# A change to a kernel

A Trainium2 kernel in Tile. Each change is traced through the code before it is run; then its result is given, and at the end why.

## The inputs

From the reference program:

~~~python
D_MODEL = 1024
BATCH = 1
SEQ = 512
DEPTH = 2
GRID_W = 64
CTX_LEN = 256
HEAD_DIM = 64
ROPE_BASE = 10000.0
EPS = 1e-6
NEG_INF = -1e30
Q_BLOCK = 128
MLA_HEADS = 8
MLA_NOPE = 64
MLA_ROPE = 32
MLA_V = 64
MLA_Q_RANK = 256
MLA_KV_RANK = 128
MLA_IN = MLA_Q_RANK + MLA_KV_RANK + MLA_ROPE
NA_HEADS = 8
NA_KR_MAX = 8
NA_KC = 16
NA_CB = 16
NA_KB = 2 * NA_KC
SWA_HEADS = 16
SWA_KV_HEADS = 2
SWA_WINDOW = 128
SWA_BLOCK = 128
D_FF = (-(-8 * D_MODEL // 3) + 255) // 256 * 256
EVEN_IN = MLA_IN + 3 * NA_HEADS * HEAD_DIM
EVEN_OUT = MLA_HEADS * MLA_V + NA_HEADS * HEAD_DIM
ODD_IN = (SWA_HEADS + 2 * SWA_KV_HEADS) * HEAD_DIM
ODD_OUT = SWA_HEADS * HEAD_DIM
N_EVEN = (DEPTH + 1) // 2
N_ODD = DEPTH // 2
kernel_name = 'hybrid_mla_natten_swa_dit'
_drawn_inputs = setup_inputs
def setup_inputs(seed: int = 0) -> dict:
    key = jax.random.key(seed)
    ks = jax.random.split(key, 20)
    nrm = jax.random.normal
    f32 = jnp.float32
    return {
        'x': nrm(ks[0], (BATCH, SEQ, D_MODEL), f32),
        'c': nrm(ks[1], (BATCH, D_MODEL), f32),
        'ctx': nrm(ks[2], (BATCH, CTX_LEN, D_MODEL), f32),
        'c_ctx': nrm(ks[3], (D_MODEL,), f32),
        'mod_w': nrm(ks[4], (DEPTH, D_MODEL, 6 * D_MODEL), f32) * (0.5 * D_MODEL ** -0.5),
        'mod_b': nrm(ks[5], (DEPTH, 6 * D_MODEL), f32) * 0.02,
        'even_w_in': nrm(ks[6], (N_EVEN, D_MODEL, EVEN_IN), f32) * D_MODEL ** -0.5,
        'mla_q_norm': 1.0 + 0.02 * nrm(ks[7], (N_EVEN, MLA_Q_RANK), f32),
        'mla_kv_norm': 1.0 + 0.02 * nrm(ks[8], (N_EVEN, MLA_KV_RANK), f32),
        'mla_w_q_up': nrm(ks[9], (N_EVEN, MLA_Q_RANK, MLA_HEADS * (MLA_NOPE + MLA_ROPE)), f32) * MLA_Q_RANK ** -0.5,
        'mla_w_uk': nrm(ks[10], (N_EVEN, MLA_HEADS, MLA_KV_RANK, MLA_NOPE), f32) * MLA_NOPE ** -0.5,
        'mla_w_uv': nrm(ks[11], (N_EVEN, MLA_HEADS, MLA_KV_RANK, MLA_V), f32) * MLA_KV_RANK ** -0.5,
        'na_rel_bias': 0.2 * nrm(ks[12], (N_EVEN, NA_HEADS, 2 * NA_KR_MAX - 1, 2 * NA_KC - 1), f32),
        'even_w_out': nrm(ks[13], (N_EVEN, EVEN_OUT, D_MODEL), f32) * EVEN_OUT ** -0.5,
        'odd_w_in': nrm(ks[14], (N_ODD, D_MODEL, ODD_IN), f32) * D_MODEL ** -0.5,
        'swa_sinks': nrm(ks[15], (N_ODD, SWA_HEADS), f32),
        'odd_w_out': nrm(ks[16], (N_ODD, ODD_OUT, D_MODEL), f32) * ODD_OUT ** -0.5,
        'ffn_w_gate_up': nrm(ks[17], (DEPTH, D_MODEL, 2 * D_FF), f32) * D_MODEL ** -0.5,
        'ffn_w_down': nrm(ks[18], (DEPTH, D_FF, D_MODEL), f32) * D_FF ** -0.5,
        'final_norm': 1.0 + 0.02 * nrm(ks[19], (D_MODEL,), f32),
    }
def setup_inputs(seed=0):
    import zlib
    import numpy as np
    out = dict(_drawn_inputs(seed))
    spreads = {}
    factors = {'mla_q_norm': 8.0,
     'mla_kv_norm': 8.0,
     'na_rel_bias': 8.0,
     'swa_sinks': 28.791,
     'final_norm': 8.108}
    for name, (base, spread) in spreads.items():
        noise = np.random.default_rng([zlib.crc32(name.encode()), seed]).standard_normal(out[name].shape)
        drawn = base * np.exp(spread * noise) if base else spread * noise
        out[name] = jnp.asarray(drawn.astype(out[name].dtype))
    for name, factor in factors.items():
        out[name] = (out[name] * factor).astype(out[name].dtype)
    return out
~~~

## The kernel

This version passes the check below.

~~~python
from collections import deque
from contextlib import ExitStack
import numpy as np
import concourse.bass as bass
from concourse import mybir
from concourse._compat import with_exitstack
F32 = mybir.dt.float32
F32R = mybir.dt.float32r
AF = mybir.ActivationFunctionType
ALU = mybir.AluOpType
AX = mybir.AxisListType
P = 128
D = 1024
KT = D // P
NL = 512
NX = 256
NT = NL + NX
GW = 64
CB = 16
NBLK = 4
EPS = 1e-6
BIG = -1e30
NFF = 22
CHUNKS = ((0, 6), (6, 6), (12, 5), (17, 5))
MLA_SCALE = 96.0 ** -0.5
LOWEST = -3.0e38
LATS = slice(0, NL)
CTXS = slice(NL, NT)
BUFS = dict(b=27, raw=4, st=12, wr=3, wh=3, wl=3, p=5, ph=4, pl=4, sm=12, nb=3)
PBUFS = dict(s=3, t=2, o=1, d=2)
LAG = 1
BG = ((0, 0.5, 1, 2, 0), 4, 2)
STEPS = ((3, 5, 4, 5), 2, 2)
HALVES = (slice(0, 256), slice(256, 512))
SWAP8 = [(i // 16) * 16 + (i % 16 + 8) % 16 for i in range(32)]
SWAP16 = [(i + 16) % 32 for i in range(32)]
def span(n):
    return max(0, n - 1), min(NBLK, n + 2)
@with_exitstack
def hybrid_kernel(ctx: ExitStack, tc, I, out):
    nc = tc.nc
    sb = ctx.enter_context(tc.tile_pool(name="sb", bufs=1))
    ps = ctx.enter_context(tc.tile_pool(name="ps", bufs=1, space=bass.MemoryType.PSUM))
    dr = ctx.enter_context(tc.tile_pool(name="dr", bufs=1, space=bass.MemoryType.DRAM))
    count = [0]
    def T(tag, shape, dt=F32):
        count[0] += 1
        return sb.tile(shape, dt, tag=tag, name=f"{tag}_{count[0]}", bufs=BUFS.get(tag, 1))
    def B(dt=F32, tag="b"):
        return T(tag, [P, NT], dt)
    def PS(tag):
        count[0] += 1
        return ps.tile([P, 512], F32, tag=tag, name=f"ps{tag}_{count[0]}", bufs=PBUFS[tag])
    ring = [0]
    def PG():
        ring[0] += 1
        return PS("stsdtsd"[ring[0] % 7])
    def dma(o, i):
        return nc.sync.dma_start(f(o), f(i))
    V, S, G, PE = nc.vector, nc.scalar, nc.gpsimd, nc.tensor
    def f(ap):
        return ap.bitcast(F32) if ap.dtype == F32R else ap
    def const(name, shape, dt=F32):
        t = T(name if dt is F32 else "nb", shape, F32)
        dma(t, I[name])
        if dt is F32:
            return t
        r = T(name + "_r", shape, dt)
        S.copy(r, t)
        return r
    cond = T("cond", [P, 2, D])
    for v in range(2):
        G.dma_start(cond[:, v, :], I["cond"][v].partition_broadcast(P))
    X = [B() for _ in range(KT)]
    for k in range(KT):
        dma(X[k][:, LATS], I["xc"][k, :, LATS])
    modb = const("modb", [P, 96])
    ident_r = const("ident", [P, P], F32R)
    ident = f(ident_r)
    eps = T("eps", [P, 1])
    V.memset(eps, EPS)
    ones = T("ones", [P, P])
    V.memset(ones, 1.0)
    zeros = T("zeros", [P, 1])
    G.memset(zeros, 0.0)
    for v in range(2):
        S.activation(cond[:, v, :], cond[:, v, :], AF.Silu)
    raw, MOD = {}, {}
    def mod_tile(l, comp, m, vecs):
        w = T("wr", [P, D])
        dma(w, I["mod_w"][l * 48 + comp * 8 + m])
        for v in vecs:
            if m == 0:
                raw[l, comp, v] = T("raw", [P, 8]), T(f"mod{l}{comp}{v}", [P, 8])
            r, t = (x[:, m : m + 1] for x in raw[l, comp, v])
            junk = T("pl", [P, D], mybir.dt.bfloat16)
            V.tensor_tensor_reduce(out=junk, in0=w, in1=cond[:, v, :], op0=ALU.mult, op1=ALU.add, scale=1.0, scalar=0.0,
                                   accum_out=r)
            at = l * 48 + comp * 8 + m
            V.scalar_tensor_tensor(t, r, 1.0 if comp in (1, 4) else 0.0, modb[:, at : at + 1],
                                   op0=ALU.add, op1=ALU.add)
            MOD[l, comp, v, m] = t
            yield
    def all_mods():
        for comp in (2, 4, 3, 5):
            for m in range(KT):
                yield from mod_tile(0, comp, m, (0, 1))
        for comp in (1, 0):
            for m in range(KT):
                yield from mod_tile(1, comp, m, (0, 1))
        for comp in (2, 4, 3, 5):
            for m in range(KT):
                yield from mod_tile(1, comp, m, (0,))
    mods = all_mods()
    def bg(n=1):
        for _ in range(n):
            next(mods, None)
    def need(l, comp):
        while (l, comp, 0 if l else 1, KT - 1) not in MOD:
            bg()
    def load_w(src, kt, m, eng=None):
        r = T("wr", [P, kt * m])
        dma(r, src)
        h = T("wh", [P, kt, m], F32R)
        hf = h.rearrange("p k m -> p (k m)")
        S.copy(hf, r)
        lo = T("wl", [P, kt, m], F32R)
        (eng or V).tensor_tensor(lo.rearrange("p k m -> p (k m)"), r, f(hf), op=ALU.subtract)
        return h, lo
    def mm3(outs, w, mov, first=True, last=True):
        wh, wl = w
        n = len(mov)
        for o, c in outs:
            for k, (mh, ml) in enumerate(mov):
                PE.matmul(o, wh[:, k], mh[:, c], start=first and k == 0, stop=False)
                PE.matmul(o, wh[:, k], ml[:, c], start=False, stop=False)
                PE.matmul(o, wl[:, k], mh[:, c], start=False, stop=last and k == n - 1)
    def banks(cols, get, rows=P):
        return [(get()[:rows, : c.stop - c.start], c) for c in cols]
    def PQ():
        return PS("d")
    outs = [0, None]
    def PO():
        outs[0] += 1
        return outs[1][:, HALVES[outs[0] % 2]]
    def split(src, eng=None, dst=None):
        p, n = src.shape
        h, lo = dst or (B(F32R), B(F32R))
        S.copy(h[:p, :n], src)
        (eng or V).tensor_tensor(lo[:p, :n], src, f(h[:p, :n]), op=ALU.subtract)
        return h, lo
    def rstd(srcs, nfeat, c, r, get=PQ, tag="p"):
        n = c.stop - c.start
        acc = B(tag=tag)
        S.activation(acc[:, :n], srcs[0][:, c], AF.Square)
        for s in srcs[1:]:
            t = B(tag=tag)
            S.activation(t[:, :n], s[:, c], AF.Square)
            V.tensor_tensor(acc[:, :n], acc[:, :n], t[:, :n], op=ALU.add)
        m, d = n // P, get()
        col, diag = T("sm", [P, 6, 2]), B(tag=tag)
        col = col.rearrange("p a b -> p (a b)")[:, :m]
        for i in range(m):
            PE.matmul(d[:, i : i + 1], acc[:, i * P : (i + 1) * P], ones[:, :1], start=True, stop=True)
        S.activation(col, d[:, :m], AF.Sqrt, bias=eps, scale=1.0 / nfeat)
        V.reciprocal(col, col)
        V.tensor_tensor(diag[:, :n].rearrange("p (a b) -> p a b", b=P), ident.unsqueeze(1).to_broadcast([P, m, P]),
                        col.unsqueeze(2).to_broadcast([P, m, P]), op=ALU.mult)
        for i in range(0, n, 512):
            w = min(512, n - i)
            d = get()
            PE.matmul(d[:, :w], ones, diag[:, i : i + w], start=True, stop=True)
            S.copy(r[:, c.start + i : c.start + i + w], d[:, :w])
    def modulate(dst, src, k, r, l, comp, v, c):
        t = B(tag="p")
        h, lo = dst
        sc, sh = MOD[l, comp + 1, v, k], MOD[l, comp, v, k]
        V.scalar_tensor_tensor(t[:, c], src[:, c], sc, r[:, c], op0=ALU.mult, op1=ALU.mult)
        S.activation(h[:, c], t[:, c], AF.Identity, bias=sh, scale=1.0)
        V.scalar_tensor_tensor(lo[:, c], t[:, c], sh, f(h[:, c]), op0=ALU.add, op1=ALU.subtract)
    def normed(src, l, comp, streams, get):
        r = B()
        res = [(B(F32R), B(F32R)) for _ in range(KT)]
        for c, v in streams:
            rstd(src, D, c, r, get)
            for k in range(KT):
                modulate(res[k], src[k], k, r, l, comp, v, c)
        return res
    def rope(dst, src, tabs, swap, scale=1.0, tag="b"):
        p = src.shape[0]
        x, y = B(tag=tag), B(tag=tag)
        S.activation(x[:p, LATS], src, AF.Copy, scale=scale)
        V.stream_shuffle(y[:p, LATS], x[:p, LATS], mask=swap)
        G.tensor_tensor(x[:p, LATS], x[:p, LATS], tabs[:p, 0, :], op=ALU.mult)
        G.tensor_tensor(y[:p, LATS], y[:p, LATS], tabs[:p, 1, :], op=ALU.mult)
        G.tensor_tensor(dst, x[:p, LATS], y[:p, LATS], op=ALU.add)
    def put_v(v, kt, src):
        n = src.shape[1]
        d = v[:, kt * P : (kt + n) * P].rearrange("p (t x) -> p t x", x=P)
        S.copy(d[:, :, :64], src)
        V.tensor_tensor(d[:, :, 64:], src, f(d[:, :, :64]), op=ALU.subtract)
    def finish_pair(po, dn, nq):
        rc, hl = T("sm", [P, 6, 2]), T("sm", [P, 6, 4], F32R)
        h, lo = (hl.rearrange("p q (s x) -> p q s x", x=2)[:, :nq, :, x] for x in range(2))
        V.reciprocal(rc[:, :nq], dn[:, :nq])
        V.tensor_copy(h, rc[:, :nq])
        V.tensor_tensor(lo, rc[:, :nq], f(h), op=ALU.subtract)
        rows = B(F32R, "p")
        for q0, n in ((0, 4), (4, 2))[: 1 if nq == 4 else 2]:
            c = slice(q0 * P, (q0 + n) * P)
            d = PS("t")
            for i in range(n):
                PE.matmul(d[:4, i * P : (i + 1) * P], hl[:, q0 + i, :], ident_r, start=True, stop=True)
            S.copy(rows[:4, c], d[:4, : n * P])
            d = PS("t")
            PE.matmul(d[:, : n * P], sel, rows[:4, c], start=True, stop=True)
            V.tensor_tensor(po[:, c], po[:, c], d[:, : n * P], op=ALU.mult)
    def turned(blocks):
        n = len(blocks) * P
        o = PS("t")
        for i, b in enumerate(blocks):
            PE.transpose(o[:, i * P : (i + 1) * P], b, ident)
        h, lo = T("ph", [P, 512], F32R), T("pl", [P, 512], F32R)
        S.copy(h[:, :n], o[:, :n])
        V.tensor_tensor(lo[:, :n], o[:, :n], f(h[:, :n]), op=ALU.subtract)
        return h, lo
    def weighted(o, v, ps_qk, qtiles):
        kts = sorted({kt for _, kt in ps_qk}, key=lambda kt: (kt < 4, kt))
        qtiles = list(qtiles)
        units, cur = [], []
        for kt in kts:
            qs = [q for q in qtiles if (q, kt) in ps_qk]
            if len(cur) + len(qs) > 4:
                units.append(cur)
                cur = []
            cur += [(kt, q) for q in qs]
        units.append(cur)
        for u in units:
            h, lo = turned([ps_qk[q, kt] for kt, q in u])
            i = 0
            while i < len(u):
                kt = u[i][0]
                n = sum(1 for x in u if x[0] == kt)
                c = slice((u[i][1] - qtiles[0]) * P, (u[i][1] - qtiles[0] + n) * P)
                w = v[:, kt * P : (kt + 1) * P]
                PE.matmul(o[:, c], w, h[:, i * P : (i + n) * P], start=kt == kts[0], stop=False)
                PE.matmul(o[:, c], w, lo[:, i * P : (i + n) * P], start=False, stop=kt == kts[-1])
                i += n
    def gather_out(side, o, dst):
        n = dst.shape[1]
        t = T("pl", [P, 512])
        a, b = 64 * side, 64 - 64 * side
        S.copy(t[a : a + 64, :n], o[b : b + 64, :n])
        V.tensor_tensor(dst[a : a + 64], o[a : a + 64, :n], t[a : a + 64, :n], op=ALU.add)
    def exps(p, c, nm, dn):
        S.activation(p[:, c], p[:, c], AF.Exp, bias=nm, scale=-1.0, accum_out=dn)
    def take(p, c, s, bias, start, nm):
        V.tensor_tensor_reduce(out=p[:, c], in0=s, in1=bias, op0=ALU.add, op1=ALU.min, scale=-1.0, scalar=start,
                               accum_out=nm)
    def latent_job(qs, side, scores, v, reach, bias, start, dn, mx, dst):
        sc = PS("s")
        for i, n in enumerate(qs):
            scores(sc[:, i * NX : (i + 1) * NX], n, CTXS)
        blocks = {}
        for i, n in enumerate(qs):
            a, z = reach(n)
            w = (z - a) * P
            s = PS("s")[:, :w]
            scores(s, n, slice(a * P, z * P))
            p = B(tag="p")
            take(p, slice(w, w + NX), sc[:, i * NX : (i + 1) * NX], zeros.to_broadcast([P, NX]), start, mx(n))
            take(p, slice(0, w), s, bias(n), mx(n), mx(n))
            exps(p, slice(0, w + NX), mx(n), dn(n))
            for j, kt in enumerate([*range(a, z), 4, 5]):
                blocks[n, kt] = p[:, j * P : (j + 1) * P]
        yield
        o = PO()
        weighted(o, v, blocks, qs)
        gather_out(side, o, dst)
    def context_job(side, scores, v, dn, mx, dst):
        sc = PS("s")
        p = B(tag="p")
        blocks = {}
        for i in range(2):
            c = slice(i * NX, (i + 1) * NX)
            scores(sc[:, c], 4 + i, CTXS)
            take(p, c, sc[:, c], zeros.to_broadcast([P, NX]), -LOWEST, mx(4 + i))
            exps(p, c, mx(4 + i), dn(4 + i))
            for j in range(2):
                blocks[i, 4 + j] = p[:, i * NX + j * P : i * NX + (j + 1) * P]
        yield
        o = PO()
        weighted(o, v, blocks, [0, 1])
        gather_out(side, o, dst)
    def head(side, scores, v, reach, bias, start, sums, mins, po, ctx_q, then=None):
        def dn(q):
            return sums[:, q, side : side + 1]
        def mx(q):
            return mins[:, q, side : side + 1]
        def last(job):
            yield from job
            if then:
                beside(then)
        if ctx_q:
            yield context_job(side, scores, v, dn, mx, po[:, CTXS])
        for half in range(2):
            qs = (2 * half, 2 * half + 1)
            job = latent_job(qs, side, scores, v, reach, bias, start, dn, mx, po[:, HALVES[half]])
            yield last(job) if half else job
    side_work = deque()
    def step(n=1):
        for _ in range(n):
            while side_work:
                try:
                    next(side_work[0])
                    break
                except StopIteration:
                    side_work.popleft()
    def drain(gen=None):
        while side_work and (gen is None or gen in side_work):
            step()
    rate, len_jobs = [(0, 0)], [1]
    def attend(jobs, lag=LAG):
        todo_j = deque()
        outs[1] = PS("o")
        for j in jobs:
            next(j)
            todo_j.append(j)
            n, units = rate[0]
            bg(int(len_jobs[0] * units) - int((len_jobs[0] - 1) * units))
            len_jobs[0] += 1
            step(n - n // 2)
            if len(todo_j) > lag:
                next(todo_j.popleft(), None)
            step(n // 2)
        for j in todo_j:
            next(j, None)
    def new_q():
        return [T("st", [P, NT], F32R) for _ in range(2)]
    def new_k():
        return [(T("st", [P, NT], F32R), T("st", [P, NT], F32R)) for _ in range(2)]
    def put_q(ts, scale):
        def use(src, c):
            for side, t in enumerate(ts):
                r, x = slice(64 * side, 64 * side + 64), slice(64 - 64 * side, 128 - 64 * side)
                if scale is None:
                    S.copy(t[r, c], src[r])
                    G.tensor_tensor(t[x, c], src[r], f(t[r, c]), op=ALU.subtract)
                    continue
                S.activation(t[r, c], src[r], AF.Copy, scale=scale)
                V.scalar_tensor_tensor(t[x, c], src[r], scale, f(t[r, c]), op0=ALU.mult, op1=ALU.subtract)
        return use
    def put_k(ks):
        def use(src, c):
            for side, (k1, k2) in enumerate(ks):
                r, x = slice(64 * side, 64 * side + 64), slice(64 - 64 * side, 128 - 64 * side)
                S.copy(k1[r, c], src[r])
                S.copy(k1[x, c], src[r])
                V.tensor_tensor(k2[r, c], src[r], f(k1[r, c]), op=ALU.subtract)
                V.tensor_tensor(k2[x, c], src[r], f(k1[r, c]), op=ALU.subtract)
        return use
    def put(t, rows=P, scale=1.0):
        def use(src, c):
            S.activation(t[:rows, c], src, AF.Copy, scale=scale)
        return use
    def stacked_scores(t1, ks):
        def scores(o, q, keys):
            x = t1[:, q * P : (q + 1) * P]
            PE.matmul(o, x, ks[0][:, keys], start=True, stop=False)
            PE.matmul(o, x, ks[1][:, keys], start=False, stop=True)
        return scores
    r = B()
    rstd(X, D, LATS, r, lambda: PS("t"))
    A = [(B(F32R), B(F32R)) for _ in range(KT)]
    def load_start(k):
        w = T("wr", [P, 768])
        dma(w, I["w_start"][k])
        return split(w, dst=(T("wh", [P, 768], F32R), T("wl", [P, 768], F32R)))
    def three(o, a, b, first, last):
        PE.matmul(o, a[0], b[0], start=first, stop=False)
        PE.matmul(o, a[0], b[1], start=False, stop=False)
        PE.matmul(o, a[1], b[0], start=False, stop=last)
    def start_products(k, c, ov, oqk):
        w = load_start(k)
        wv = [x[:, :512] for x in w]
        for i, o in enumerate(ov):
            tok = slice(c.start + i * P, c.start + (i + 1) * P)
            three(o, [x[:, tok] for x in A[k]], wv, k == 0, k == KT - 1)
        for i, o in enumerate(oqk):
            three(o, [x[:, 512 + i * P : 640 + i * P] for x in w], [x[:, c] for x in A[k]], k == 0, k == KT - 1)
    ov = [PS("s"), PS("s"), PS("s"), PS("t")]
    oqk = [PS("d"), PS("d")]
    for k in range(KT):
        for comp in (1, 0):
            for _ in mod_tile(0, comp, k, (0, 1)):
                pass
        dma(X[k][:, CTXS], I["xc"][k, :, CTXS])
        modulate(A[k], X[k], k, r, 0, 0, 0, LATS)
        start_products(k, LATS, ov, oqk)
    sel = const("sel", [4, P], F32R)
    rstd(X, D, CTXS, r, lambda: PS("t"))
    for k in range(KT):
        modulate(A[k], X[k], k, r, 0, 0, 1, CTXS)
    VN = [[B(F32R) for _ in range(2)] for _ in range(4)]
    def put_vs(vs, kt, o):
        for h in range(8):
            put_v(vs[h // 2][h % 2], kt, o[:, 64 * h : 64 * h + 64].unsqueeze(1))
    t1, ks = new_q(), new_k()
    put_q(t1, 0.125)(oqk[0], LATS)
    put_k(ks)(oqk[1], LATS)
    for t in range(4):
        put_vs(VN, t, ov[t])
    ov = [PS("s"), PS("s")]
    oqk = [PS("d")[:, :NX], PS("t")[:, :NX]]
    for k in range(KT):
        start_products(k, CTXS, ov, oqk)
    put_q(t1, 0.125)(oqk[0], CTXS)
    put_k(ks)(oqk[1], CTXS)
    for t in range(2):
        put_vs(VN, 4 + t, ov[t])
    def project(src, use, cols=(LATS, CTXS), m=P, every=2):
        w = load_w(src, KT, m)
        for c in cols:
            o, _ = banks([c], PQ, m)[0]
            for k in range(KT):
                mm3([(o, c)], (w[0][:, k : k + 1], w[1][:, k : k + 1]), A[k : k + 1], k == 0, k == KT - 1)
                if k % every == every - 1:
                    yield
            use(o, c)
    def beside(gen):
        side_work.append(gen)
        return gen
    def nb_tiles(h):
        ts = [T("nb", [P, 640]) for _ in range(2)]
        for i in range(2):
            dma(ts[i], I["nb"][h, i])
        cut = (slice(0, 256), slice(256, 640), slice(0, 384), slice(384, 640))
        return lambda n: ts[n // 2][:, cut[n]]
    def put_rope(t, tabs, swap, rows=P, scale=1.0, tag="b"):
        def use(src, c):
            if c is LATS:
                rope(t[:rows, c], src, tabs, swap, scale, tag)
            else:
                S.activation(t[:rows, c], src, AF.Copy, scale=scale)
        return use
    def gained(tiles, g0):
        r = B()
        rstd(tiles, P * len(tiles), slice(0, NT), r, tag="b")
        res = []
        for i, t in enumerate(tiles):
            V.scalar_tensor_tensor(t, t, gains[:, g0 + i : g0 + i + 1], r, op0=ALU.mult, op1=ALU.mult)
            res.append(split(t, G))
        return res
    rope0 = const("rope0", [P, 2, NL])
    gains = const("mla_gain", [P, 3])
    ON, lat_raw, kr = [], [], []
    sets = [(t1, ks)]
    def na_operands(p):
        sets.append((new_q(), new_k()))
        yield from project(I["w_in0"][p], put_q(sets[p][0], 0.125))
        yield from project(I["w_in0"][p + 4], put_k(sets[p][1]))
    def latent_raw(i):
        lat_raw.append(B())
        yield from project(I["w_in0"][8 + i], put(lat_raw[i]))
    def finish(po, sums, nq):
        finish_pair(po, sums, nq)
        yield
    def cut(w, a, m):
        return w[0][:, :, a : a + m], w[1][:, :, a : a + m]
    def up(w, mov, use):
        for c in (LATS, CTXS):
            o = banks([c], PQ)
            mm3(o, w, mov)
            use(*o[0])
            yield
    VM, KR, QR, KA, QA = [], [], [], [], []
    kn, qn, wu = [], [], {}
    ROPE, NOPE, USED = (slice(64, 96), slice(32, 64)), (slice(0, 64), slice(64, 128)), (slice(0, 96), slice(0, 128))
    def latent_key():
        kr.append(B())
        yield from project(I["w_kr"], put_rope(kr[0], rope0, SWAP8, 32, tag="p"), m=32)
    def latent_norms():
        wu["ckv"] = gained(lat_raw[2:], 2)
        yield
        wu["cq"] = gained(lat_raw[:2], 0)
        yield
    def mla_prepare():
        wu["kv"] = load_w(I["w_ukv"], 2, 512, G)
        w = load_w(I["w_qr"], 2, 256, G)
        wu["qn"] = load_w(I["w_qn"], 2, 512, G)
        KR.extend(split(kr[0][:32, :NT], G))
        VM.extend([B(F32R) for _ in range(2)] for _ in range(4))
        yield
        yield from pair_ups(0)
        for i in range(2):
            t = B()
            yield from up(cut(w, i * P, P), wu["cq"], put_rope(t, rope0, SWAP8, scale=MLA_SCALE))
            QR.append(split(t, G))
    def pair_ups(p):
        kn.append(B())
        qn.append(B())
        wk = wu["kv"]
        yield from up(cut((wk[0][:, 0:1], wk[1][:, 0:1]), p * P, P), wu["ckv"], put(kn[p]))
        yield from up(cut(wu["qn"], p * P, P), wu["cq"], put(qn[p], scale=MLA_SCALE))
        for t0, n in ((0, 4), (4, 2)):
            o = PQ()
            for i in range(n):
                tok = slice((t0 + i) * P, (t0 + i + 1) * P)
                three(o[:, i * P : (i + 1) * P], [x[:, tok] for x in wu["ckv"][0]],
                      [x[:, 1, p * P : (p + 1) * P] for x in wk], True, True)
            for s in range(2):
                put_v(VM[p][s], t0, o[:, : n * P].rearrange("p (t x) -> p t x", x=P)[:, :, 64 * s : 64 * s + 64])
            yield
    def na_jobs():
        for p in range(4):
            gs = [beside(na_operands(p + 1))] if p < 3 else []
            gs += [beside(latent_raw(i)) for i in ((), (0, 1), (2,), ())[p]]
            if p == 2:
                gs += [beside(latent_key())]
            if p == 3:
                beside(latent_norms())
                beside(mla_prepare())
            rate[0] = STEPS[0][p], BG[0][p]
            po = B()
            sums, mins = T("sm", [P, 6, 2]), T("sm", [P, 6, 2])
            for s in range(2):
                t1, ks = sets[p]
                yield from head(s, stacked_scores(t1[s], ks[s]), VN[p][s], span, nb_tiles(2 * p + s), -LOWEST, sums, mins,
                                po, True, finish(po, sums, 6) if s else None)
            for g in gs:
                drain(g)
            ON.append(po)
    attend(na_jobs())
    drain()
    KA += [[T("st", [P, NT], F32R) for _ in range(2)] for _ in range(2)]
    QA += [[[T("st", [P, NT], F32R) for _ in range(2)] for _ in range(2)] for _ in range(2)]
    for t in [*KA[1], *QA[1][0], *QA[1][1]]:
        S.copy(t[:32], zeros[:32].to_broadcast([32, NT]))
    for s in range(2):
        for i in range(2):
            S.copy(KA[s][i][ROPE[s]], f(KR[i][:32]))
    def latent_operands(h):
        p, s = divmod(h, 2)
        r, u = NOPE[s], USED[s]
        rr = slice(32 * (h % 4), 32 * (h % 4) + 32)
        (ka, kc), (qa, qb) = KA[s], QA[s][p % 2]
        for x, (hi, lo) in ((kn[p], (ka, kc)), (qn[p], (qa, qb))):
            S.copy(hi[r], x[r])
            G.tensor_tensor(lo[r], x[r], f(hi[r]), op=ALU.subtract)
        G.dma_start(qa[ROPE[s]], QR[h // 4][0][rr])
        G.dma_start(qb[ROPE[s]], QR[h // 4][1][rr])
        def scores(o, q, keys):
            q = slice(q * P, (q + 1) * P)
            PE.matmul(o, qa[u, q], ka[u, keys], start=True, stop=False)
            PE.matmul(o, qb[u, q], ka[u, keys], start=False, stop=False)
            PE.matmul(o, qa[u, q], kc[u, keys], start=False, stop=True)
        return scores
    OM, O = [], []
    def mla_jobs():
        rate[0] = STEPS[1], BG[0][4]
        ready = [latent_operands(0), latent_operands(1)]
        for h in range(8):
            p, s = divmod(h, 2)
            if s == 0:
                g = beside(pair_ups(p + 1)) if p < 3 else None
                po = B()
                sums, mins = T("sm", [P, 6, 2]), T("sm", [P, 6, 2])
            yield from head(s, ready[h], VM[p][s], lambda n: (0, 4), lambda n: zeros.to_broadcast([P, NL]), -LOWEST, sums,
                            mins, po, True, finish(po, sums, 6) if s else None)
            if s == 0 and g:
                drain(g)
            if h < 6:
                ready.append(latent_operands(h + 2))
            if h == 6:
                O.extend(split(o) for o in ON)
            if s == 1:
                OM.append(po)
    attend(mla_jobs())
    drain()
    need(0, 2)
    H = []
    for k in range(KT):
        t = B()
        dma(t, I["xc"][k])
        H.append(t)
    O += [split(o, dst=(B(F32R, "st"), B(F32R))) for o in OM]
    def add_residual(m, o, l, comp, v, c, dst=None):
        g = MOD[l, comp, v, m]
        if dst is None or v:
            V.scalar_tensor_tensor((dst or H[m])[:, c], o, g, H[m][:, c], op0=ALU.mult, op1=ALU.add)
            return
        d = dst[:, c].rearrange("p (r n c) -> p n r c", n=4, r=8)
        for n in range(NBLK):
            b = slice(n * P, (n + 1) * P)
            V.scalar_tensor_tensor(d[:, n], o[:, b].rearrange("p (r c) -> p r c", r=8), g,
                                   H[m][:, b].rearrange("p (r c) -> p r c", r=8), op0=ALU.mult, op1=ALU.add)
    def output(src, mov, l, comp, streams, dst=None):
        for c, v in streams:
            for m in range(KT):
                w = load_w(src(m), len(mov), P)
                o = banks([c], PG)
                mm3(o, w, mov)
                add_residual(m, o[0][0], l, comp, v, c, dst and dst[m])
                bg(BG[2])
    STREAMS0 = ((LATS, 0), (CTXS, 1))
    STREAMS1 = ((HALVES[0], 0), (HALVES[1], 0))
    output(lambda m: I["w_out0"][m], O, 0, 2, STREAMS0)
    def ffn(l, streams):
        need(l, 3)
        need(l, 4)
        a = normed(H, l, 3, streams, PG)
        wide = [c for c, _ in streams] if l == 0 else [LATS]
        for ci, (k0, kc) in enumerate(CHUNKS):
            hs = []
            for j in range(k0, k0 + kc):
                cols = [c for c, _ in streams] if j < 2 else wide
                s = B(tag="p")
                dst = [B(F32R, "st") for i in range(2)]
                og = banks(cols, PG)
                mm3(og, load_w(I["w_gu"][l, j, 0], KT, P), a)
                for o, c in og:
                    S.activation(s[:, c], o, AF.Silu)
                ou = banks(cols, PG)
                mm3(ou, load_w(I["w_gu"][l, j, 1], KT, P), a)
                for o, c in ou:
                    V.tensor_tensor(s[:, c], s[:, c], o, op=ALU.mult)
                    S.copy(dst[0][:, c], s[:, c])
                    V.tensor_tensor(dst[1][:, c], s[:, c], f(dst[0][:, c]), op=ALU.subtract)
                hs.append(dst)
                bg(BG[1])
            need(l, 5)
            src = lambda m: I["w_dn"][l, m, :, k0 * P : (k0 + kc) * P]
            if ci < len(CHUNKS) - 1:
                for m in range(KT):
                    o = banks(wide, PG)
                    mm3(o, load_w(src(m), kc, P), hs)
                    for i, (x, c) in enumerate(o):
                        add_residual(m, x, l, 5, i, c)
            else:
                new = [B() for _ in range(KT)] if l == 0 else None
                output(src, hs, l, 5, streams, new)
        return new
    H = ffn(0, STREAMS0)
    need(1, 0)
    need(1, 1)
    A = normed(H, 1, 0, STREAMS0, PG)
    parked = []
    for k in range(KT):
        t = dr.tile([P, NL], F32, name=f"parked{k}")
        dma(t, H[k][:, LATS])
        parked.append(t)
    rope1 = T("rope0", [P, 2, NL])
    dma(rope1, I["rope1"])
    mask = T("nb", [P, 384])
    dma(mask, I["swa_mask"])
    sink_bc = const("sink_bc", [P, 16])
    sink_neg = T("sink_neg", [P, 16])
    V.tensor_scalar(sink_neg, sink_bc, -1.0, None, op0=ALU.mult)
    k32, v32, KS = B(), B(), new_k()
    beside(project(I["w_in1"][8], put_rope(k32, rope1, SWAP16)))
    drain()
    put_k(KS)(k32, slice(0, NT))
    beside(project(I["w_in1"][9], put(v32)))
    drain()
    VS = [B(F32R), B(F32R)]
    for t in range(6):
        o = PS("t")
        PE.transpose(o[:, :P], v32[:, t * P : (t + 1) * P], ident)
        for s in range(2):
            put_v(VS[s], t, o[:, :P].rearrange("p (t x) -> p t x", x=P)[:, :, 64 * s : 64 * s + 64])
    def swa_bias(n):
        a, z = span(n)
        return mask[:, (a - n + 1) * P : (z - n + 1) * P]
    sets = {}
    def swa_queries(p):
        q, sets[p] = B(), new_q()
        yield from project(I["w_in1"][p], put_rope(q, rope1, SWAP16, scale=0.125), (LATS,))
        put_q(sets[p], None)(q[:, LATS], LATS)
    OS, O = [], []
    def swa_finish(p, po, sums, mins):
        extra = T("sm", [P, 4, 2])
        for s in range(2):
            S.activation(extra[:, :, s], mins[:, :4, s], AF.Exp, bias=sink_bc[:, 2 * p + s : 2 * p + s + 1], scale=1.0)
        V.tensor_tensor(sums[:, :4], sums[:, :4], extra, op=ALU.add)
        finish_pair(po, sums, 4)
        yield
    def swa_jobs():
        for p in range(8):
            kv = p // 4
            g = beside(swa_queries(p + 2)) if p < 6 else None
            po = B()
            sums, mins = T("sm", [P, 6, 2]), T("sm", [P, 6, 2])
            for s in range(2):
                h = 2 * p + s
                yield from head(s, stacked_scores(sets[p][s], KS[kv]), VS[kv], span, swa_bias, sink_neg[:, h : h + 1], sums,
                                mins, po, False, swa_finish(p, po, sums, mins) if s else None)
            if g:
                drain(g)
            OS.append(po)
    beside(swa_queries(0))
    beside(swa_queries(1))
    drain()
    rate[0] = STEPS[2], 0
    attend(swa_jobs())
    drain()
    need(1, 2)
    H = []
    for k in range(KT):
        t = B()
        dma(t[:, LATS], parked[k])
        H.append(t)
    O = [split(o[:, LATS], dst=(B(F32R, "st"), B(F32R))) for o in OS]
    output(lambda m: I["w_out1"][m], O, 1, 2, STREAMS1)
    ffn(1, STREAMS1)
    fn = const("final_norm", [P, 8])
    r = B()
    for c in HALVES:
        rstd(H, D, c, r, PG)
        for m in range(KT):
            o = B(tag="p")
            V.scalar_tensor_tensor(o[:, c], H[m][:, c], fn[:, m : m + 1], r[:, c], op0=ALU.mult, op1=ALU.mult)
            dma(out[m, :, c], o[:, c])
def _panels(w, m=P):
    k, n = w.shape
    return np.ascontiguousarray(w.reshape(k // P, P, n // m, m).transpose(2, 1, 0, 3)).reshape(n // m, P, -1)
def _rope_table(pos, half, rep):
    inv = (np.float32(10000.0) ** (-np.arange(0, half, 2, dtype=np.float32) / np.float32(half))).astype(np.float32)
    rows = []
    for x in pos:
        ang = inv[:, None] * x.astype(np.float32)[None, :]
        c, s = np.cos(ang), np.sin(ang)
        rows.append(np.stack([np.concatenate([c, c]), np.concatenate([-s, s])], axis=1))
    return np.ascontiguousarray(np.tile(np.concatenate(rows), (rep, 1, 1)).astype(np.float32))
def _arrange(a):
    t = np.arange(NL)
    n, rr, cc = t // 128, (t // CB) % 8, t % CB
    perm = rr * GW + n * CB + cc
    r = {}
    xc = np.concatenate([a["x"][0][perm], a["ctx"][0]], axis=0)
    r["xc"] = xc.T.reshape(KT, P, NT)
    r["cond"] = np.concatenate([a["c"], a["c_ctx"][None]], axis=0)
    r["mod_w"] = a["mod_w"].transpose(0, 2, 1).reshape(96, P, D)
    r["modb"] = a["mod_b"].reshape(96, P).T
    w = a["even_w_in"][0]
    mla, na = w[:, :416], w[:, 416:]
    r["w_in0"] = _panels(np.concatenate([na[:, :1024], mla[:, :384]], axis=1))
    r["w_kr"] = _panels(mla[:, 384:], 32)[0]
    r["w_start"] = np.concatenate([na[:, 1024:], na[:, :128], na[:, 512:640]], axis=1).reshape(KT, P, 768)
    qu = a["mla_w_q_up"][0].reshape(256, 8, 96)
    r["w_qn"] = _panels(qu[:, :, :64].reshape(256, 512), 512)[0]
    r["w_qr"] = _panels(qu[:, :, 64:].reshape(256, 256), 256)[0]
    uk = a["mla_w_uk"][0].transpose(1, 0, 2).reshape(P, 512)
    uv = a["mla_w_uv"][0].transpose(1, 0, 2).reshape(P, 512)
    r["w_ukv"] = np.concatenate([uk, uv], axis=1)
    r["mla_gain"] = np.concatenate([a["mla_q_norm"][0].reshape(2, P), a["mla_kv_norm"]], axis=0).T
    r["rope0"] = _rope_table((perm // GW, perm % GW), 16, 4)
    r["rope1"] = _rope_table((t // GW, t % GW), 32, 2)
    bias = np.pad(a["na_rel_bias"][0], ((0, 0), (0, 0), (0, 1)), constant_values=BIG)
    u = np.arange(P)
    ur, uc = u // CB, u % CB
    tiles = []
    for qb in range(NBLK):
        for kb in range(*span(qb)):
            qc, kc = qb * CB + uc[:, None], kb * CB + uc[None, :]
            start = np.clip(qc - 8, 0, GW - 16)
            ok = (kc >= start) & (kc < start + 16)
            tiles.append(bias[:, ur[None, :] - ur[:, None] + 7, np.where(ok, kc - qc + 15, 31)])
    r["nb"] = np.concatenate(tiles, axis=2).reshape(8, P, 2, 640).transpose(0, 2, 1, 3)
    r["w_out0"] = _panels(np.concatenate([a["even_w_out"][0][512:], a["even_w_out"][0][:512]], axis=0))
    gu = a["ffn_w_gate_up"].reshape(2, KT, P, 2, NFF, P)
    r["w_gu"] = gu.transpose(0, 4, 3, 2, 1, 5).reshape(2, NFF, 2, P, 1024)
    dn = a["ffn_w_down"].reshape(2, NFF, P, KT, P)
    r["w_dn"] = dn.transpose(0, 3, 2, 1, 4).reshape(2, KT, P, NFF * P)
    r["w_in1"] = _panels(a["odd_w_in"][0])
    r["w_out1"] = _panels(a["odd_w_out"][0])
    s = a["swa_sinks"][0]
    r["sink_bc"] = np.tile(s[None], (P, 1))
    d = u[:, None] - u[None, :]
    prev, nxt = np.where(d <= 0, 0, BIG), np.where(d >= 0, 0, BIG)
    r["swa_mask"] = np.concatenate([prev, 0 * d, nxt], axis=1)
    r["final_norm"] = a["final_norm"].reshape(8, P).T
    r["ident"] = np.eye(P)
    r["sel"] = (np.arange(4)[:, None] // 2 == u[None, :] // 64).astype(np.float32)
    return {k: np.ascontiguousarray(x, dtype=np.float32) for k, x in r.items()}
_INS = ['x', 'c', 'ctx', 'c_ctx', 'mod_w', 'mod_b', 'even_w_in', 'mla_q_norm', 'mla_kv_norm', 'mla_w_q_up',
        'mla_w_uk', 'mla_w_uv', 'na_rel_bias', 'even_w_out', 'odd_w_in', 'swa_sinks', 'odd_w_out',
        'ffn_w_gate_up', 'ffn_w_down', 'final_norm']
_OUTS = [((1, 512, 1024), 'float32')]
def kernel(**inputs):
    import numpy as _np
    import concourse.bacc as _bacc
    import concourse.tile as _tile
    from concourse import mybir as _mybir
    from concourse.bass_utils import run_bass_kernel_spmd as _run
    nc = _bacc.Bacc("TRN2", target_bir_lowering=False, num_devices=1)
    arrays, args = {}, {}
    for name, a in _arrange({n: _np.asarray(inputs[n]) for n in _INS}).items():
        arrays[f"in_{name}_dram"] = a
        args[name] = nc.dram_tensor(f"in_{name}_dram", a.shape, _mybir.dt.from_np(a.dtype), kind="ExternalInput").ap()
    out = nc.dram_tensor("out_0_dram", (KT, P, NL), F32, kind="ExternalOutput").ap()
    with _tile.TileContext(nc) as tc:
        hybrid_kernel(tc, args, out)
    r = _run(nc, [arrays], core_ids=[0])
    got = r.results[0]["out_0_dram"].reshape(D, NL)
    return _np.ascontiguousarray(got.T)[None]
~~~

## The check

Each version is built for the chip and then run in the instruction-level simulator with its race detector on. The run must end, and the outputs must be finite and agree with the reference within bounds. A version can fail by a data race, a semaphore race, a deadlock, NaN or inf, wrong values, a read of memory that it has not written, or a refusal by the build. The simulator fills memory that was never written with NaN and refuses most reads of bytes that still belong to an earlier tile. Tile gives a tile its slot at its first write; tiles of one tag take their slots in the order in which the code first writes them, while other ready work may be reordered; a deadlock over slots is found when the kernel is built.

## Change 1, to the kernel above

~~~diff
--- before.py
+++ after.py
@@ -29,7 +29,7 @@
 BUFS = dict(b=27, raw=4, st=12, wr=3, wh=3, wl=3, p=5, ph=4, pl=4, sm=12, nb=3)
 PBUFS = dict(s=3, t=2, o=1, d=2)
 LAG = 1
-BG = ((0, 0.5, 1, 2, 0), 4, 2)
+BG = ((0.5, 0.5, 0.5, 0.5, 0), 5, (3, 0), (0, 0))
 STEPS = ((3, 5, 4, 5), 2, 2)
 HALVES = (slice(0, 256), slice(256, 512))
 SWAP8 = [(i // 16) * 16 + (i % 16 + 8) % 16 for i in range(32)]
@@ -115,9 +115,10 @@
     def bg(n=1):
         for _ in range(n):
             next(mods, None)
-    def need(l, comp):
-        while (l, comp, 0 if l else 1, KT - 1) not in MOD:
+    def mod(*which):
+        while which not in MOD:
             bg()
+        return MOD[which]
     def load_w(src, kt, m, eng=None):
         r = T("wr", [P, kt * m])
         dma(r, src)
@@ -149,14 +150,16 @@
         S.copy(h[:p, :n], src)
         (eng or V).tensor_tensor(lo[:p, :n], src, f(h[:p, :n]), op=ALU.subtract)
         return h, lo
-    def rstd(srcs, nfeat, c, r, get=PQ, tag="p"):
+    def square_sum(acc, src, c, tag="p"):
         n = c.stop - c.start
-        acc = B(tag=tag)
-        S.activation(acc[:, :n], srcs[0][:, c], AF.Square)
-        for s in srcs[1:]:
-            t = B(tag=tag)
-            S.activation(t[:, :n], s[:, c], AF.Square)
-            V.tensor_tensor(acc[:, :n], acc[:, :n], t[:, :n], op=ALU.add)
+        t = B(tag=tag)
+        S.activation(t[:, :n], src[:, c], AF.Square)
+        if acc is None:
+            return t
+        V.tensor_tensor(acc[:, :n], acc[:, :n], t[:, :n], op=ALU.add)
+        return acc
+    def rstd(acc, nfeat, c, r, get=PQ, tag="p"):
+        n = c.stop - c.start
         m, d = n // P, get()
         col, diag = T("sm", [P, 6, 2]), B(tag=tag)
         col = col.rearrange("p a b -> p (a b)")[:, :m]
@@ -171,21 +174,37 @@
             d = get()
             PE.matmul(d[:, :w], ones, diag[:, i : i + w], start=True, stop=True)
             S.copy(r[:, c.start + i : c.start + i + w], d[:, :w])
+    def rms(srcs, c, r, get=PQ, tag="p"):
+        acc = None
+        for s in srcs:
+            acc = square_sum(acc, s, c, tag)
+        rstd(acc, P * len(srcs), c, r, get, tag)
     def modulate(dst, src, k, r, l, comp, v, c):
         t = B(tag="p")
         h, lo = dst
-        sc, sh = MOD[l, comp + 1, v, k], MOD[l, comp, v, k]
+        sc, sh = mod(l, comp + 1, v, k), mod(l, comp, v, k)
         V.scalar_tensor_tensor(t[:, c], src[:, c], sc, r[:, c], op0=ALU.mult, op1=ALU.mult)
         S.activation(h[:, c], t[:, c], AF.Identity, bias=sh, scale=1.0)
         V.scalar_tensor_tensor(lo[:, c], t[:, c], sh, f(h[:, c]), op0=ALU.add, op1=ALU.subtract)
-    def normed(src, l, comp, streams, get):
-        r = B()
-        res = [(B(F32R), B(F32R)) for _ in range(KT)]
-        for c, v in streams:
-            rstd(src, D, c, r, get)
+    class Norm:
+        def __init__(self, src, use):
+            self.src, self.use, self.acc, self.r = src, use, None, None
+        def add(self, k, c):
+            self.acc = square_sum(self.acc if k else None, self.src[k], c)
+        def rest(self, c, v):
+            self.r = self.r or B()
+            rstd(self.acc, D, c, self.r, PG)
+            yield
             for k in range(KT):
-                modulate(res[k], src[k], k, r, l, comp, v, c)
-        return res
+                self.use(k, self.r, c, v)
+                yield
+    def modulated(src, l, comp):
+        res = []
+        def use(k, r, c, v):
+            if k == len(res):
+                res.append((B(F32R), B(F32R)))
+            modulate(res[k], src[k], k, r, l, comp, v, c)
+        return Norm(src, use), res
     def rope(dst, src, tabs, swap, scale=1.0, tag="b"):
         p = src.shape[0]
         x, y = B(tag=tag), B(tag=tag)
@@ -370,7 +389,7 @@
             PE.matmul(o, x, ks[1][:, keys], start=False, stop=True)
         return scores
     r = B()
-    rstd(X, D, LATS, r, lambda: PS("t"))
+    rms(X, LATS, r, lambda: PS("t"))
     A = [(B(F32R), B(F32R)) for _ in range(KT)]
     def load_start(k):
         w = T("wr", [P, 768])
@@ -398,7 +417,7 @@
         modulate(A[k], X[k], k, r, 0, 0, 0, LATS)
         start_products(k, LATS, ov, oqk)
     sel = const("sel", [4, P], F32R)
-    rstd(X, D, CTXS, r, lambda: PS("t"))
+    rms(X, CTXS, r, lambda: PS("t"))
     for k in range(KT):
         modulate(A[k], X[k], k, r, 0, 0, 1, CTXS)
     VN = [[B(F32R) for _ in range(2)] for _ in range(4)]
@@ -445,7 +464,7 @@
         return use
     def gained(tiles, g0):
         r = B()
-        rstd(tiles, P * len(tiles), slice(0, NT), r, tag="b")
+        rms(tiles, slice(0, NT), r, tag="b")
         res = []
         for i, t in enumerate(tiles):
             V.scalar_tensor_tensor(t, t, gains[:, g0 + i : g0 + i + 1], r, op0=ALU.mult, op1=ALU.mult)
@@ -577,7 +596,6 @@
                 OM.append(po)
     attend(mla_jobs())
     drain()
-    need(0, 2)
     H = []
     for k in range(KT):
         t = B()
@@ -585,7 +603,7 @@
         H.append(t)
     O += [split(o, dst=(B(F32R, "st"), B(F32R))) for o in OM]
     def add_residual(m, o, l, comp, v, c, dst=None):
-        g = MOD[l, comp, v, m]
+        g = mod(l, comp, v, m)
         if dst is None or v:
             V.scalar_tensor_tensor((dst or H[m])[:, c], o, g, H[m][:, c], op0=ALU.mult, op1=ALU.add)
             return
@@ -594,21 +612,27 @@
             b = slice(n * P, (n + 1) * P)
             V.scalar_tensor_tensor(d[:, n], o[:, b].rearrange("p (r c) -> p r c", r=8), g,
                                    H[m][:, b].rearrange("p (r c) -> p r c", r=8), op0=ALU.mult, op1=ALU.add)
-    def output(src, mov, l, comp, streams, dst=None):
-        for c, v in streams:
+    def output(src, mov, l, comp, streams, norm, units, dst=None):
+        rest = iter(())
+        for i, (c, v) in enumerate(streams):
             for m in range(KT):
                 w = load_w(src(m), len(mov), P)
                 o = banks([c], PG)
                 mm3(o, w, mov)
                 add_residual(m, o[0][0], l, comp, v, c, dst and dst[m])
-                bg(BG[2])
+                norm.add(m, c)
+                next(rest, None)
+                bg(units[i])
+            for _ in rest:
+                pass
+            rest = norm.rest(c, v)
+        for _ in rest:
+            pass
     STREAMS0 = ((LATS, 0), (CTXS, 1))
     STREAMS1 = ((HALVES[0], 0), (HALVES[1], 0))
-    output(lambda m: I["w_out0"][m], O, 0, 2, STREAMS0)
-    def ffn(l, streams):
-        need(l, 3)
-        need(l, 4)
-        a = normed(H, l, 3, streams, PG)
+    norm, a = modulated(H, 0, 3)
+    output(lambda m: I["w_out0"][m], O, 0, 2, STREAMS0, norm, BG[2])
+    def ffn(l, a, streams, new, norm):
         wide = [c for c, _ in streams] if l == 0 else [LATS]
         for ci, (k0, kc) in enumerate(CHUNKS):
             hs = []
@@ -628,7 +652,6 @@
                     V.tensor_tensor(dst[1][:, c], s[:, c], f(dst[0][:, c]), op=ALU.subtract)
                 hs.append(dst)
                 bg(BG[1])
-            need(l, 5)
             src = lambda m: I["w_dn"][l, m, :, k0 * P : (k0 + kc) * P]
             if ci < len(CHUNKS) - 1:
                 for m in range(KT):
@@ -637,13 +660,13 @@
                     for i, (x, c) in enumerate(o):
                         add_residual(m, x, l, 5, i, c)
             else:
-                new = [B() for _ in range(KT)] if l == 0 else None
-                output(src, hs, l, 5, streams, new)
-        return new
-    H = ffn(0, STREAMS0)
-    need(1, 0)
-    need(1, 1)
-    A = normed(H, 1, 0, STREAMS0, PG)
+                while new is not None and len(new) < KT:
+                    new.append(B())
+                output(src, hs, l, 5, streams, norm, BG[3], new)
+    new = []
+    norm, A = modulated(new, 1, 0)
+    ffn(0, a, STREAMS0, new, norm)
+    H = new
     parked = []
     for k in range(KT):
         t = dr.tile([P, NL], F32, name=f"parked{k}")
@@ -703,23 +726,20 @@
     rate[0] = STEPS[2], 0
     attend(swa_jobs())
     drain()
-    need(1, 2)
     H = []
     for k in range(KT):
         t = B()
         dma(t[:, LATS], parked[k])
         H.append(t)
     O = [split(o[:, LATS], dst=(B(F32R, "st"), B(F32R))) for o in OS]
-    output(lambda m: I["w_out1"][m], O, 1, 2, STREAMS1)
-    ffn(1, STREAMS1)
+    norm, a = modulated(H, 1, 3)
+    output(lambda m: I["w_out1"][m], O, 1, 2, STREAMS1, norm, (0, 0))
+    def finished(m, r, c, v):
+        o = B(tag="p")
+        V.scalar_tensor_tensor(o[:, c], H[m][:, c], fn[:, m : m + 1], r[:, c], op0=ALU.mult, op1=ALU.mult)
+        dma(out[m, :, c], o[:, c])
     fn = const("final_norm", [P, 8])
-    r = B()
-    for c in HALVES:
-        rstd(H, D, c, r, PG)
-        for m in range(KT):
-            o = B(tag="p")
-            V.scalar_tensor_tensor(o[:, c], H[m][:, c], fn[:, m : m + 1], r[:, c], op0=ALU.mult, op1=ALU.mult)
-            dma(out[m, :, c], o[:, c])
+    ffn(1, a, STREAMS1, None, Norm(H, finished))
 def _panels(w, m=P):
     k, n = w.shape
     return np.ascontiguousarray(w.reshape(k // P, P, n // m, m).transpose(2, 1, 0, 3)).reshape(n // m, P, -1)
~~~

### Trace

1. The hunks in diff order.
- `BG` changes shape: five background rates, then 5, then the pairs `(3, 0)` and `(0, 0)`.
- `need` becomes `mod(*which)`, which pulls `bg()` until the key exists and returns it.
- `rstd` is cut into `square_sum` (tag `p`), `rstd(acc, ...)` and the wrapper `rms`.
- `modulate` asks `mod` for its shift and scale.
- `normed` becomes class `Norm` (`add`, generator `rest`) plus `modulated`, whose `use` takes two `b` tiles per k.
- The start, the context norm and `gained` call `rms`.
- `need(0, 2)` goes, and `add_residual` calls `mod`.
- `output` gains `norm` and `units`, and steps a `rest` generator between m trips.
- `ffn` takes `a`, `new` and `norm`; the layer-1 input norm, the layer-1 output and the final norm move onto the same scheme.

2. `BG` indices. `BG[0][p]` for p = 0..3 gives 0.5 and `BG[0][4]` is 0. `BG[1]` is 5. `BG[2]` and `BG[3]` are passed as `units`, indexed by i = 0 and 1, since both stream lists have two entries. The layer-1 call passes `(0, 0)`. Every index exists.

3. Does `mod` always terminate? The generator yields (0; 2,4,3,5) and (1; 1,0) for both vectors, then (1; 2,4,3,5) for v = 0. `add_residual(…, l=1, …)` and `modulate` on layer 1 after attention use `STREAMS1`, where v = 0. In `ffn` the non-final chunks call `add_residual(m, x, l, 5, i, c)`; for layer 1 `wide` is `[LATS]`, so i is 0. For `A`, comps 1 and 0 exist with v = 1. Each unit writes both vectors before `MOD` holds both only across a yield, and each requested key arrives. The start keys come from the direct `mod_tile` loop. This closes.

4. `rms` against the old `rstd`. For the first source `acc is None` returns the squared tile; later sources square into a second tile and add. `P * len(srcs)` is 1024 for `X`, 384 or less for `gained` as before (256 and 128). For `X` on `LATS`, acc holds columns 0..511 and `rstd` reads n = 512. Same arithmetic.

5. Names in the new classes. `new` is an empty list when `modulated(new, 1, 0)` is called, but `while new is not None and len(new) < KT` fills it before `output`, and `Norm.src` is that same list. `dst and dst[m]` then sees eight tiles. With `None` the while is skipped. `fn` is bound before `ffn(1, ...)` runs `finished`. `H = new` comes after the layer-0 work, so `add_residual` reads the old `H` there. Closed.

6. `b` slots in the first `output`: can the earlier norm block itself? `H` holds 8, the `ON` splits 8, and the `OM` splits 4 (their high parts are `st`). That is 20 of 27, plus `r` makes 21. In the context stream m = 1, 2, 3 take three pairs, reaching 27. `use(3)` at m = 4 must wait until the `O` tiles are last read, by the matmuls of m = 7.

7. Does m = 7 depend on the stalled pair? `load_w` takes `wr`, `wh`, `wl`; `banks` takes PSUM; `add_residual` writes into `H`. None takes `b` or the stalled tile. Tag `p` holds the context accumulator and the `t` tiles of `use(3)`, `use(4)`, `use(5)`; the fifth slot carries each square in turn and then `use(6)`. So the matmuls of m = 7 are ready work and release 12 slots. No cycle is visible, though the release lies later in code order than the stalled write.

8. `b` slots in the layer-0 last chunk. `new` 8, `r` 1, pairs growing by two per m while one `H` tile leaves per m: at m = 7 about 8 + 1 + 14 + 1 = 24. The gate/up operands `a` have had their last read by then. Layer 1: `H` 8, `O` 8, `r` 1, then five pairs fill 27 and the sixth waits for the m = 7 matmuls as in step 7. No cycle.

9. When does `rest` read the accumulator? The lines at stream end are `rest = norm.rest(c, v)`. `rest` contains `yield`, so that call runs nothing: it binds c = `LATS`, v = 0, but `self.acc` is not read. The first stream began with `iter(())`, so its `next(rest, None)` calls do nothing.

10. Context stream, m = 0, by hand. `add_residual` finishes, then `norm.add(m, c)` runs with k = 0: `self.acc = square_sum(self.acc if k else None, self.src[k], c)`. With acc `None` it makes a new `p` tile, writes `t[:, :256]` (n = 768 − 512 = 256) and returns it. The accumulator of the latent stream is no longer named by `self.acc`.

11. Only then comes `next(rest, None)`, which starts the body: `self.r = B()`, then `rstd(self.acc, D, c, self.r, PG)` with c = `LATS`. Here n = 512 and m = 4, and the loop reads `acc[:, i * P : (i + 1) * P]` for i = 0..3. Trips i = 0 and 1 read columns 0..255, which hold context squares of feature tile 0 alone. Trips i = 2 and 3 read columns 256..511.

12. Who writes columns 256..511 of that tile before the read? Only `square_sum` touches it; each later context `add` writes `acc[:, :n]` with n = 256 too. Nobody writes them in any order. The slot was used by many `p` tiles before, so the bytes belong to an earlier tile. The TensorE read of them is outside anything this tile holds.

13. Remaining places. The second `rest` call, for `CTXS`, is drained after the loop with the full context accumulator, so it is sound. The last chunk of `ffn(0)` repeats the fault with the same 512 against 256. In layer 1 both halves are 256 wide, so the first half's norm would use one feature tile's squares of the second half: finite but wrong.

14. Weighing. Steps 10 to 12 are certain on every schedule, because the wrong tile is bound while the Python code is traced. The first such read is in the layer-0 attention output, before any wrong value could reach the output comparison. The only rival is a build-time slot deadlock from step 6, which step 7 argues against. The forecast is a refused read of bytes that the accumulator tile never received.

Verdict before the run: it reads memory that it has not written, or goes out of bounds (chance of passing: 3 in 100).

### Result

The version read memory that it had not written, or went out of bounds.

~~~text
RuntimeError: Attempt to read data for sbuf tensor p_1185_5102 (id: 855) accessed memory that's potentially conflicting with
  - p_1143_4910 (line 48, id: 817)
~~~

## Trying a fix

Steps 9 to 12 found it: `p_1185_5102` is likely the one-feature context accumulator, and the refused bytes its unwritten upper columns, still belonging to `p_1143_4910`. Binding the accumulator when `rest` is created cures both layer-0 outputs and the layer-1 halves named in step 13.

~~~diff
--- before.py
+++ after.py
@@ -192,7 +192,7 @@
         def add(self, k, c):
             self.acc = square_sum(self.acc if k else None, self.src[k], c)
-        def rest(self, c, v):
+        def rest(self, acc, c, v):
             self.r = self.r or B()
-            rstd(self.acc, D, c, self.r, PG)
+            rstd(acc, D, c, self.r, PG)
             yield
             for k in range(KT):
@@ -626,5 +626,5 @@
             for _ in rest:
                 pass
-            rest = norm.rest(c, v)
+            rest = norm.rest(norm.acc, c, v)
         for _ in rest:
             pass
~~~

Generator arguments are bound at the call, so each deferred norm reads its own stream's full sum. The old accumulator now lives beside the new one until the first step: with the diagonal that is three of five `p` slots. The remaining risk is the `b` wait at `use(3)`; the last matmuls need neither `b` nor the stalled pair, and `p` peaks at five with squares still cycling, so a deadlock looks unlikely. Chance of passing: 84 in 100.

The patched version passed the check.

The run confirms that the outputs agree within bounds once each deferred norm keeps its own sum; it was not run on a chip. The patch cures the fault at the one call that serves both layers, and shows no other place to mend. The change's interleaving stays; the price is one `p` slot held until the first step has read it. The three slots counted in the try are an upper bound, because the diagonal is first written after the matmuls that last read the old accumulator. The new `BG` rates were not tested alone.

## Why change 1 failed

The deciding rule is Python's: a call of a generator function evaluates its arguments at once, but an attribute read in its body is read only when a `next` reaches that line, here the first `next`. Before the change `rstd` built `acc` as a local and consumed it in the same call, so no later stream could rebind it.

By the code a chip would be harmed (not run): latent tokens in columns 0 to 255 would be scaled by the context squares of one feature tile, the rest by stale bytes.

The trace in hindsight. Steps 9 to 12 decided it, and the refused read of an earlier tile's bytes agrees with step 12.

Step 3 is false in "Each unit writes both vectors": the `yield` in `mod_tile` stands inside `for v in vecs`, so one `bg()` step makes one vector's entry. Its conclusion that `mod` ends still holds, because each requested key is produced eventually.

The doubt of steps 6 and 7 over `b` slots is settled: the failing version was built and reached the simulator, and the patched version ran to its end; the recount 20, 21, 27 holds. The layer-1 fault of step 13 is real in the code, but the failing run stopped before its values could be compared; the captured accumulator cures it too.

To carry over. When a change turns an immediate call into a generator resumed inside a later loop, list each attribute and outer name its body reads and check whether anything rebinds it between the call and the `next` that reads it; arguments are bound at the call, attributes and outer names are not.
